# A change to a kernel

A Trainium2 kernel in raw Bass. Each change is traced through the code before it is run; then its result is given, and at the end why.

## The inputs

From the reference program:

~~~python
D_MODEL = 1024
BATCH = 1
SEQ = 256
DEPTH = 1
N_MIXERS = 2
EPS = 1e-5
CONV_WIDTH = 31
CONF_INNER = D_MODEL
SSM_EXPAND = 2
D_INNER = SSM_EXPAND * D_MODEL
SSM_HEAD_DIM = 64
SSM_HEADS = D_INNER // SSM_HEAD_DIM
SSM_GROUPS = 8
SSM_STATE = 128
SSM_CONV = 4
SSD_CHUNK = 128
SSM_CONV_DIM = D_INNER + 2 * SSM_GROUPS * SSM_STATE
SSM_IN_WIDTH = 2 * D_INNER + 2 * SSM_GROUPS * SSM_STATE + SSM_HEADS
N_EXPERTS = 32
TOP_K = 4
D_FF = D_MODEL
SWIGLU_LIMIT = 7.0
SWIGLU_ALPHA = 1.702
MOE_BLOCK = 256
kernel_name = 'hybrid_conformer_mamba2_moe_adaln'
~~~

The reference program's inputs, by name, type and shape:

~~~text
x: float32 [1, 256, 1024]
c: float32 [1, 1024]
ada_w: float32 [1, 1024, 6144]
ada_b: float32 [1, 6144]
mix_norm_g: float32 [1, 1024]
ffn_norm_g: float32 [1, 1024]
conf_pw1_w: float32 [1, 1024, 2048]
conf_pw1_b: float32 [1, 2048]
conf_dw_w: float32 [1, 31, 1024]
conf_dw_b: float32 [1, 1024]
conf_ln_g: float32 [1, 1024]
conf_ln_b: float32 [1, 1024]
conf_pw2_w: float32 [1, 1024, 1024]
conf_pw2_b: float32 [1, 1024]
ssm_in_w: float32 [0, 1024, 6176]
ssm_conv_w: float32 [0, 4, 4096]
ssm_conv_b: float32 [0, 4096]
ssm_dt_bias: float32 [0, 32]
ssm_a_log: float32 [0, 32]
ssm_d: float32 [0, 32]
ssm_norm_g: float32 [0, 2048]
ssm_out_w: float32 [0, 2048, 1024]
router_w: float32 [1, 1024, 32]
router_b: float32 [1, 32]
exp_w1: float32 [1, 32, 1024, 2048]
exp_b1: float32 [1, 32, 2048]
exp_w2: float32 [1, 32, 1024, 1024]
exp_b2: float32 [1, 32, 1024]
final_norm_g: float32 [1024]
~~~

## The kernel

This version passes the check below. Parts that the changes do not touch are left out, as marked.

~~~python
from contextlib import ExitStack
import concourse.bass as bass
from concourse import mybir
F32 = mybir.dt.float32
BF16 = mybir.dt.bfloat16
I32 = mybir.dt.int32
U32 = mybir.dt.uint32
ALU = mybir.AluOpType
ACT = mybir.ActivationFunctionType
AX = mybir.AxisListType
P = 128
EPS = 1e-5
LIMIT = 7.0
ALPHA = 1.702
TOP_K = 4
NARROW = 64
# ... lines 17 to 25 stand in the diff
    E = router_w.shape[2]
    F = exp_w2.shape[2]
    TAPS = dw_w.shape[1]
    PAD = TAPS - 1
    KT = D // P
    TT = T // P
    H = F // 2
    EXTRA = 8
    NCH = 12
    GROUPS = 3
    stream = [("ada", k) for k in range(KT)]
    for t in range(KT):
        stream += [("pw1", t)]
    stream += [("ada", KT + k) for k in range(2 * KT)]
    stream += [("pw2", q) for q in range(4)]
    number = {what: n for n, what in enumerate(stream)}
    CH_EXP = len(stream)
    assert E == 32 and T == 2 * WIDE and D == 1024 and NCH == RING and CH_EXP % RING == 0
    ctx = ExitStack()
    with ctx:
        def sb(name, shape, dt=F32):
# ... lines 47 to 71 stand in the diff
            xT[:, 4 + 2 * n:6 + 2 * n, :].rearrange("p k s -> p (k s)") for n in range(2)]
        glu = sb("glu", [P, 2, T])
        gate4 = glu[:, 0, :].rearrange("p (t r e) -> p t r e", t=TT, r=4)
        gateT4 = glu[:, 1, :]
        onehot = sb("onehot", [P, 2, TT, P])
        onehotT = sb("onehotT", [P, 2, TT, P])
# ... lines 78 to 91 stand in the diff
        cwide = sb("cwide", [P, KT, 32])
        modcol = sb("modcol", [P, GROUPS, 16])
        a1 = sb("a1", [P, KT])
        a2 = sb("a2", [P, KT])
        g1b = sb("g1b", [P, KT])
        b1s = sb("b1s", [3 * E, 2 * F], BF16)
        b1f = sb("b1f", [E, 2 * F])[:, :]
        b2f = sb("b2f", [P, H])
        g2half = sb("g2half", [P, H])
        g2full = sb("g2full", [P, D])
        rw = sb("rw", [P, KT, E])
        rb = sb("rb", [E, 1])
        ident = sb("ident", [P, P])
        mean_of = sb("mean_of", [P, P])
        ones_bf = sb("ones_bf", [P, P], BF16)
        before = sb("before", [P, P], BF16)
# ... lines 108 to 111 left out
        eps = sb("eps", [P, 1])
# ... lines 113 to 136 left out
        fin = sb("fin", [P, TT])
# ... lines 138 to 142 left out
        bank = [ctx.enter_context(nc.psum_tensor(f"bank{n}", [P, 512], F32)) for n in range(8)]
        S_PS = [bank[6:8], bank[4:6]]
        s_x, s_vec, s_dw, s_b1 = sem("x_in"), sem("vec_in"), sem("dw_in"), sem("b1_in")
        s_rw, s_g2b, s_fng, s_out = sem("rw_in"), sem("late_in"), sem("fng_in"), sem("out_done")
        landed = [sem(f"landed{n}") for n in range(RING)]
        used = sem("chunks_used")
        s_const, s_const_v = sem("const_ready"), sem("const_v_ready")
        p_vec, p_dw, p_x, v_vec, v_dw = sem("vec_turned"), sem("dw_turned"), sem("x_turned"), sem("vcol_ready"), sem("dwcol_ready")
        v_xa, v_xv, s_sq, p_st, s_root, s_rstd = (sem(n) for n in
# ... lines 152 to 160 stand in the diff
        p_h2, s_hi, s_rest, s_mid, s_lo = sem("h2_turned"), sem("h_hi"), sem("h_rest"), sem("h_mid"), sem("h_lo")
        s_negm, s_prob, s_mask, p_pos, s_tab = sem("negmax_ready"), sem("prob_ready"), sem("mask_ready"), sem("pos_done"), sem("tables_ready")
        s_h2v, s_lov, s_gate, p_gT, s_gT, p_g2, s_b2g, p_b2, p_x2, s_x2c = (sem(n) for n in
            ("h2_ready_dve", "h_lo_dve", "gate_ready", "gate_turned", "gateT_ready", "g2_spread", "b2g_ready", "b2_done", "x2_turned", "x2_copied"))
        dve = sem("vector_steps")
        pool_s = sem("gpsimd_steps")
        sel_ready, xg_done, xg_ready, oT_done, oT_ready = (sem(n) for n in
            ("select_ready", "gathered", "xg_ready", "onehot_turned", "onehotT_ready"))
        g_clamped, sig_ready, act_ready, aT_done, aT_ready = (sem(n) for n in
            ("g_clamped", "sigmoid_ready", "act_ready", "act_turned", "actT_ready"))
        y_ready, sc_done, acc_done, u_clamped, mid_act = (sem(n) for n in
            ("y_ready", "scattered", "accumulated", "u_clamped", "glu_product"))
        x_sp, x_sel = sem("extra_experts"), sem("extra_selected")
        s_sum, s_ssq, s_fr, s_fin, s_ff = sem("sum_ready"), sem("sumsq_ready"), sem("final_root"), sem("final_scaled"), sem("final_rstd")
        block = ctx.enter_context(nc.Block())
        C0, MG, FG, PB1, DB, LG, LB, PB2, AB = 0, 8, 16, 24, 40, 48, 56, 64, 72
        def w_slot(n):
            return ring[:, n % RING, :]
        def chunk_in(n):
            return landed[n % RING], 16 * (n // RING + 1)
# ... lines 181 to 183 left out
        def either(eng, is_wide, emit):
            with eng.If(is_wide > 0):
                emit(True)
            with eng.Else():
# ... lines 188 to 209 stand in the diff
                if n >= RING:
                    sp.wait_ge(used, n - RING + 1)
                dst = w_slot(n)
                if what == "ada":
                    src = ada_w[0, (k % KT) * P:(k % KT + 1) * P, k // KT * 2048:(k // KT + 1) * 2048]
                elif what == "pw1":
                    dst = dst.rearrange("p (h k n) -> p h k n", h=2, k=KT)
                    src = pw1_v[:, :, :, k * P:(k + 1) * P]
                else:
                    dst = dst.rearrange("p (k n) -> p k n", k=KT)
# ... lines 220 to 225 stand in the diff
                                     exp_b2[0, :, g // 2 * H:(g // 2 + 1) * H]).then_inc(s_g2b, 16)
            w1_rows = exp_w1[0].rearrange("e (k p) n -> e k p n", p=P)
            w2_rows = exp_w2[0].rearrange("e (q a p) n -> e q p a n", p=P, a=2)
            def expert(i, e):
                for q in range(NCH):
                    sp.wait_ge(used, i * NCH + (CH_EXP + q - RING + 1))
                    if q < KT:
                        dst = w_slot(q)
                        src = w1_rows[bass.ds(e, 1), q, :, :].rearrange("e p n -> (e p) n")
                    else:
                        dst = w_slot(q).rearrange("p (a n) -> p a n", a=2)
                        src = w2_rows[bass.ds(e, 1), q - KT, :, :, :].rearrange("e p a n -> (e p) a n")
                    sp.dma_start(dst, src).then_inc(landed[q], 16)
            with sp.Fori(0, E) as e:
                expert(e, e)
            sp.wait_ge(s_tab, 1)
            more = sp.value_load(extras[0:1, 0:1], min_val=0, max_val=EXTRA)
            with sp.If(more > 0):
                sp.wait_ge(x_sp, 1)
                with sp.Fori(0, more) as i:
                    e = sp.value_load(eidx[0:1, bass.ds(i, 1)], min_val=0, max_val=E - 1)
                    expert(i + E, e)
            for t in range(TT):
                sp.wait_ge(s_fin, t + 1)
                sp.dma_start(out[0, t * P:(t + 1) * P, :], acc[:, t, :]).then_inc(s_out, 16)
            sp.wait_ge(s_out, 16 * TT)
        @block.gpsimd
        def _(pool):
            n = [0]
# ... lines 255 to 261 stand in the diff
            pool.wait_ge(pool_s, 3)
            pool.affine_select(out=ident[:, :], in_=ident[:, :], compare_op=ALU.not_equal, fill=1.0,
                               base=0, pattern=[[-1, P]], channel_multiplier=1).then_inc(s_const, 1)
# ... lines 265 to 269 left out
            pool.iota(iota_w[:, :, :], pattern=[[WIDE, 2], [1, WIDE]], base=0, channel_multiplier=0,
                      allow_small_or_imprecise_dtypes=True).then_inc(s_const, 1)
            pool.iota(iota_n[:, :, :], pattern=[[0, 2], [1, NARROW]], base=0, channel_multiplier=0,
# ... lines 273 to 288 stand in the diff
                pool.tensor_tensor(hsplit[:, 2, t, d0:d0 + 512], rest[b], hsplit[:, 1, t, d0:d0 + 512],
                                   ALU.subtract).then_inc(s_lo, 1)
        @block.scalar
        def _(a):
            n = [0]
            def step(ins):
# ... lines 295 to 300 stand in the diff
            a.activation(cact[:, :], vcol[:, C0:C0 + KT], ACT.Silu).then_inc(s_cact, 1)
            for b in range(2):
                a.wait_ge(p_x, b + 1)
                a.activation(xT[:, 2 * b:2 * b + 2, :], bank[2 + b][:, :].rearrange("p (k s) -> p k s", k=2),
                             ACT.Copy).then_inc(v_xa, 1)
            def squares(lo, hi, src):
                return a.activation(scratch[:, lo:hi, :], src[:, lo:hi, :], ACT.Square)
            a.wait_ge(v_xa, 2)
            squares(0, 4, xT).then_inc(s_sq, 1)
            a.wait_ge(v_xv, 2)
            squares(4, 8, xT).then_inc(s_sq, 1)
            def sqrt(k, b):
                a.wait_ge(p_st, k)
                a.wait_ge(s_const_v, 1)
                a.activation(root, bank[b][:, 0:T], ACT.Sqrt, bias=eps[:, 0:1]).then_inc(s_root, 1)
            sqrt(1, 6)
            def modrow_out(g):
# ... lines 318 to 367 stand in the diff
                             bias=vcol[:, LB + k:LB + k + 1]).then_inc(s_silu, 1)
            modrow_out(2)
            for m in range(KT):
                a.wait_ge(p_pw2, m // 2 + 1) if m % 2 == 0 else a.wait_ge(used, number["pw2", m // 2] + 1)
# ... lines 372 to 375 left out
                a.activation(glu[:, m % 2, :], bank[1 + m % 4][:, 0:T], ACT.Identity,
                             scale=modcol[:, 1, m:m + 1], bias=g1b[:, m:m + 1]).then_inc(s_y2, 1)
                if m >= 1:
                    a.wait_ge(s_x2, m)
# ... lines 380 to 386 stand in the diff
                             bias=modcol[:, 1, 8 + k:9 + k]).then_inc(s_h2, 1)
            for b in range(4):
                t, d0 = b // 2, (b % 2) * 512
                a.wait_ge(p_x2, b + 1)
                a.activation(acc[:, t, d0:d0 + 512], bank[1 + b][:, :], ACT.Copy).then_inc(s_x2c, 1)
            a.dma_start(fng, final_g.partition_broadcast(P)).then_inc(s_fng, 16)
            def high(b):
                t, d0 = b // 2, (b % 2) * 512
                a.wait_ge(p_h2, b + 1)
                a.activation(hsplit[:, 0, t, d0:d0 + 512], bank[1 + b][:, :], ACT.Copy).then_inc(s_hi, 1)
# ... lines 397 to 400 left out
            for b in range(4):
                t, d0 = b // 2, (b % 2) * 512
                a.wait_ge(s_rest, b + 1)
                a.activation(hsplit[:, 1, t, d0:d0 + 512], rest[b], ACT.Copy).then_inc(s_mid, 1)
            a.wait_ge(s_negm, 1)
            for t in range(TT):
                a.activation(prob[:, t, :], top[:, t, 0:TOP_K], ACT.Exp, bias=negm[:, t:t + 1],
                             accum_out=psum4[:, t:t + 1]).then_inc(s_prob, 1)
            def xg_out(cnt, b, w):
                a.wait_ge(xg_done, cnt)
                if w:
                    a.activation(xg[:, b, 0:4, :], bank[4][:, :].rearrange("p (k s) -> p k s", k=4), ACT.Copy)
                    a.activation(xg[:, b, 4:8, :], bank[5][:, :].rearrange("p (k s) -> p k s", k=4),
                                 ACT.Copy).then_inc(xg_ready, 1)
                else:
                    a.activation(xg[:, b, :, 0:NARROW], bank[4][:, :].rearrange("p (k s) -> p k s", k=KT),
                                 ACT.Copy).then_inc(xg_ready, 1)
            def oT_out(cnt, b):
                a.wait_ge(oT_done, cnt)
                a.activation(onehotT[:, b, :, :], bank[6][:, 0:TT * P].rearrange("p (t s) -> p t s", t=TT),
                             ACT.Copy).then_inc(oT_ready, 1)
            def sigmoids(i2, w):
                c = H if w else H // 2
                for h in range(2):
                    a.wait_ge(g_clamped, i2 + (h + 1))
                    a.activation(act[:, h * c:(h + 1) * c], g_lim[h][:, 0:c], ACT.Sigmoid,
                                 scale=ALPHA).then_inc(sig_ready, 1)
            def actT_out(i2, w):
                q = 4 if w else 2
                for h in range(2):
                    a.wait_ge(aT_done, i2 + (h + 1))
                    a.activation(actT[:, q * h:q * h + q, :],
                                 bank[5 - h][:, 0:q * P].rearrange("p (q s) -> p q s", q=q),
                                 ACT.Copy).then_inc(aT_ready, 1)
# ... lines 435 to 456 left out
            for t in range(TT):
                a.wait_ge(s_sum, 1)
                a.activation(ring[:, t, 0:D], acc[:, t, :], ACT.Square, accum_out=ssq[:, t:t + 1]).then_inc(s_ssq, 1)
            for t in range(TT):
                a.wait_ge(s_ssq, t + 1)
                a.activation(fin[:, t:t + 1], ssq[:, t:t + 1], ACT.Sqrt, scale=1.0 / D,
                             bias=eps[:, 0:1]).then_inc(s_fr, 1)
        @block.vector
        def _(v):
            n = [0]
            def step(ins):
                n[0] += 1
                ins.then_inc(dve, 1)
                return n[0]
            def link(ins):
                v.wait_ge(dve, step(ins))
            step(v.memset(ones_bf[:, :], 1.0))
            step(v.memset(mean_of[:, :], 1.0 / D))
# ... lines 475 to 481 stand in the diff
            v.wait_ge(dve, n[0])
            v.wait_ge(s_const_v, 1)
# ... lines 484 to 491 stand in the diff
                              bank[4 + b][:, :].rearrange("p (k s) -> p k s", k=2)).then_inc(v_xv, 1)
            v.wait_ge(s_cact, 1)
            v.tensor_copy(cwide[:, :, :], cact[:, :].unsqueeze(2).to_broadcast([P, KT, 32])).then_inc(s_cwide, 1)
            def rstd_out(k):
                v.wait_ge(s_root, k)
                v.reciprocal(rstd, root).then_inc(s_rstd, 1)
                v.wait_ge(s_rstd, k)
            def over_tiles(ap, k):
                return ap.unsqueeze(1).to_broadcast([P, k, T])
            rstd_out(1)
# ... lines 502 to 518 stand in the diff
                v.tensor_tensor(modcol[:, g, :].rearrange("p (j q) -> p j q", j=4), turned,
                                vcol[:, AB + 16 * g:AB + 16 * g + 16].rearrange("p (j q) -> p j q", j=4),
                                ALU.add).then_inc(s_mod, 1)
                v.wait_ge(s_mod, g + 1)
            v.wait_ge(v_vec, 1)
            modulation(0)
            link(v.scalar_tensor_tensor(out=a1[:, :], in0=modcol[:, 0, 8:16], scalar=1.0, in1=vcol[:, MG:MG + KT],
                                        op0=ALU.add, op1=ALU.mult))
# ... lines 527 to 579 stand in the diff
            v.wait_ge(p_g2, 1)
            v.wait_ge(s_g2b, 16 * 5)
            for r in range(2):
                step(v.tensor_tensor(g2full[:, r * H:(r + 1) * H], bank[6 + r][:, :],
                                     g2full[:, r * H:(r + 1) * H], ALU.add))
# ... lines 585 to 590 stand in the diff
            v.wait_ge(s_x2, KT)
            rstd_out(3)
            for q in range(5):
                if q < 4:
                    v.tensor_tensor(hT[:, 2 * q:2 * q + 2, :], xT[:, 2 * q:2 * q + 2, :],
                                    over_tiles(rstd, 2), ALU.mult).then_inc(s_n2, 1)
                if q:
                    k = 2 * q - 1
                    v.wait_ge(s_n2, q)
                    v.tensor_scalar(hT[:, k, :], hT[:, k, :], a2[:, k:k + 1], modcol[:, 1, 8 + k:9 + k],
                                    ALU.mult, ALU.add).then_inc(s_h2v, 1)
            v.wait_ge(s_n2, 4)
            step(v.memset(onehotT[:, 1, :, :], 0.0))
            v.wait_ge(dve, n[0])
            v.tensor_tensor(b2g, b2f[:, :], g2half[:, :], ALU.mult).then_inc(s_b2g, 1)
            v.wait_ge(p_log, 1)
            v.wait_ge(s_rw, 32)
            v.tensor_scalar(logT[:, :], bank[6][0:E, 0:T], rb[:, 0:1], None, ALU.add).then_inc(s_logT, 1)
            v.wait_ge(p_log2, 1)
            link(v.tensor_copy(logit[:, :, :], bank[7][:, 0:TT * E].rearrange("p (t e) -> p t e", t=TT)))
# ... lines 611 to 613 left out
            v.tensor_scalar(negm[:, :], top[:, :, 0], -1.0, None, ALU.mult).then_inc(s_negm, 1)
# ... lines 615 to 629 left out
            def low(b):
                t, d0 = b // 2, (b % 2) * 512
                v.wait_ge(s_mid, b + 1)
                v.tensor_tensor(hsplit[:, 2, t, d0:d0 + 512], rest[b], hsplit[:, 1, t, d0:d0 + 512],
                                ALU.subtract).then_inc(s_lov, 1)
# ... lines 635 to 694 left out
            def activations(i2, w):
# ... lines 696 to 705 left out
                for h in range(2):
                    v.wait_ge(mid_act, i2 + (h + 1))
                    v.wait_ge(sig_ready, i2 + (h + 1))
                    v.tensor_tensor(act[:, h * c:(h + 1) * c], act[:, h * c:(h + 1) * c], u_lim[h][:, 0:c],
                                    ALU.mult).then_inc(act_ready, 1)
            def y_out(w):
                if w:
                    v.tensor_tensor(ysb[:, 0, :], bank[2][:, :], g2full[:, 0:H], ALU.mult)
                    v.tensor_tensor(ysb[:, 1, :], bank[3][:, :], g2full[:, H:], ALU.mult).then_inc(y_ready, 1)
                else:
                    v.tensor_tensor(ysb[:, 0, :], bank[2][:, :], g2half[:, :], ALU.mult).then_inc(y_ready, 1)
            def item(it, j, ws):
                i, i2 = it * UNROLL, it * (2 * UNROLL) + 2 * j
                ch = it * (UNROLL * NCH) + (CH_EXP + NCH * j)
                def select_next(w):
                    v.wait_ge(used, ch - 4)
# ... lines 722 to 725 left out
                def middle(w):
                    v.wait_ge(used, ch + KT)
                    activations(i2, w)
                    v.wait_ge(used, ch + NCH)
# ... lines 730 to 734 left out
            v.tensor_scalar(eidx[:, :], order[0:1, :], -1.0, float(E), ALU.mult, ALU.add).then_inc(x_sp, 1)
# ... lines 736 to 749 left out
            with v.If(more > 0):
                with v.Fori(0, more) as i:
# ... lines 752 to 754 left out
                    v.wait_ge(used, i * NCH + (CH_EXP + E * NCH + KT))
                    activations(i * 2 + 2 * E, True)
                    v.wait_ge(used, i * NCH + (CH_EXP + E * NCH + NCH))
# ... lines 758 to 761 left out
                    v.tensor_copy(most[:, :], eps[:, :]).then_inc(x_sel, 1)
# ... lines 763 to 765 left out
            v.tensor_copy(frstd[:, 0:1], eps[:, :]).then_inc(s_sum, 1)
            v.wait_ge(s_fng, 16)
            for t in range(TT):
                v.wait_ge(s_fr, t + 1)
                v.reciprocal(frstd[:, t:t + 1], fin[:, t:t + 1]).then_inc(s_ff, 1)
                v.wait_ge(s_ff, t + 1)
                v.scalar_tensor_tensor(out=acc[:, t, :], in0=acc[:, t, :], scalar=frstd[:, t:t + 1], in1=fng,
                                       op0=ALU.mult, op1=ALU.mult).then_inc(s_fin, 1)
        @block.tensor
        def _(pe):
            mm, tr = pe.matmul, pe.transpose
# ... lines 777 to 786 stand in the diff
                    ins = tr(bank[2 + k // 2][:, (k % 2) * T + t * P:(k % 2) * T + (t + 1) * P],
                             acc[:, t, k * P:(k + 1) * P], ident[:, :])
                if k % 2:
                    ins.then_inc(p_x, 1)
            def mean(b, src, k):
                return mm(bank[b][:, 0:T], mean_of[:, :], src[:, k, :], start=(k == 0), stop=(k == KT - 1))
            pe.wait_ge(s_const_v, 1)
            for k in range(KT):
                if k % 4 == 0:
                    pe.wait_ge(s_sq, k // 4 + 1)
                ins = mean(6, scratch, k)
            ins.then_inc(p_st, 1)
            def ada(kk):
# ... lines 800 to 809 stand in the diff
                pe.wait_ge(s_row, g + 1)
                if g:
                    pe.wait_ge(s_mod, g)
# ... lines 813 to 838 stand in the diff
                    for k in range(KT):
                        if t == 0 and h == 0:
                            pe.wait_ge(s_h, k + 1)
                        ins = mm(bank[1 + t % 2][:, h * T:(h + 1) * T], w[:, h, k, :], hT[:, k, :],
                                 start=(k == 0), stop=(k == KT - 1))
# ... lines 844 to 890 stand in the diff
                t, d0 = b // 2, (b % 2) * 4
                for k in range(4):
                    ins = tr(bank[1 + b][:, k * P:(k + 1) * P], xT[:, d0 + k, t * P:(t + 1) * P], ident[:, :])
                ins.then_inc(p_x2, 1)
            pe.wait_ge(s_rw, 32)
            for k in range(KT):
                pe.wait_ge(s_h2v if k % 2 else s_h2, k // 2 + 1)
                ins = mm(bank[6][0:E, 0:T], rw[:, k, :], hT[:, k, :], start=(k == 0), stop=(k == KT - 1))
            ins.then_inc(p_log, 1)
            pe.wait_ge(s_logT, 1)
            for t in range(TT):
                ins = tr(bank[7][:, t * E:(t + 1) * E], logT[:, t * P:(t + 1) * P], ident[0:E, 0:E])
            ins.then_inc(p_log2, 1)
            for b in range(4):
                t, d0 = b // 2, (b % 2) * 4
                pe.wait_ge(s_x2c, b + 1)
                for k in range(4):
                    ins = tr(bank[1 + b][:, k * P:(k + 1) * P], hT[:, d0 + k, t * P:(t + 1) * P], ident[:, :])
# ... lines 909 to 915 left out
            mm(pos[:, 2 * E:3 * E], ones_bf[:, :], mask_bf[:, 1, :], start=False, stop=True).then_inc(p_pos, 1)
# ... lines 917 to 942 left out
            def up_bias(b, w):
                for n in range(2):
                    for h in range(2):
                        m, dst = (WIDE, bank[2 * h + n][:, :]) if w else (NARROW, bank[n][64 * h:64 * h + 64, :])
                        mm(dst, bias_of[:, b, 0:m], b1s[:, n * F + h * H:n * F + (h + 1) * H],
                           start=True, stop=False)
            def up(i, b, w, ks):
                for k in ks:
                    wk = arrived(i, k)
                    for n in range(2):
                        for h in range(2):
                            m, dst = (WIDE, bank[2 * h + n][:, :]) if w else (NARROW, bank[n][64 * h:64 * h + 64, :])
# ... lines 955 to 957 left out
            def down(i, i2, w):
# ... lines 959 to 966 left out
                for f in range(KT):
# ... lines 968 to 970 left out
                    for r in range(2):
                        if w:
                            dst, lhsT = bank[2 + r][:, :], actT[:, f, :]
                        else:
                            dst, lhsT = bank[2][64 * r:64 * r + 64, :], actT[:, f % 4, 64 * (f // 4):64 * (f // 4) + 64]
# ... lines 976 to 1065 left out
~~~

## The check

Each version is built for the chip and then run in the instruction-level simulator with its race detector on. The run must end, and the outputs must be finite and agree with the reference within bounds. A version can fail by a data race, a semaphore race, a deadlock, NaN or inf, wrong values, a read of memory that it has not written, or a refusal by the build. The simulator fills memory that was never written with NaN and refuses most reads of bytes that still belong to an earlier tile.

## Change 1, to the kernel above

~~~diff
--- before.py
+++ after.py
@@ -17,9 +17,8 @@
 WIDE = 128
 RING = 12
 UNROLL = 2
-PE_TAPS, PE_TAPS_LAST = 3, 9
-POOL_TAPS, POOL_TAPS_LAST = 12, 10
-DIAGS = PE_TAPS + PE_TAPS_LAST
+SHIFTS = 4
+BLK = 32
 def build_trunk(nc, x, c, ada_w, ada_b, mix_g, ffn_g, pw1_w, pw1_b, dw_w, dw_b, ln_g, ln_b,
                 pw2_w, pw2_b, router_w, router_b, exp_w1, exp_b1, exp_w2, exp_b2, final_g, out):
     T, D = x.shape[1], x.shape[2]
@@ -47,25 +46,20 @@
             return ctx.enter_context(nc.sbuf_tensor(name, shape, dt))
         def sem(name):
             return ctx.enter_context(nc.semaphore(name))
-        def share(t):
-            on_pe = PE_TAPS_LAST if t == KT - 1 else PE_TAPS
-            return on_pe, on_pe + (POOL_TAPS_LAST if t == KT - 1 else POOL_TAPS)
-        diags_to = [sum(share(u)[0] for u in range(t + 1)) for t in range(KT)]
-        def pairs(t):
-            return (share(t)[1] - share(t)[0]) // 2
-        pairs_to = [sum(pairs(u) for u in range(t + 1)) for t in range(KT)]
         ring = sb("ring", [P, RING, 2048])
         xT = sb("xT", [P, KT, T])
         hT = sb("hT", [P, KT, T])
         acc = sb("acc", [P, TT, D])
-        arena = sb("arena", [P, KT * (PAD + T) + KT * T])
-        upad = arena[:, 0:KT * (PAD + T)].rearrange("p (k s) -> p k s", k=KT)
-        conv = arena[:, KT * (PAD + T):].rearrange("p (k s) -> p k s", k=KT)
+        STEPS = (TAPS + SHIFTS - 1) // SHIFTS
+        NB = P // BLK
+        UW = T + STEPS * SHIFTS
+        arena = sb("arena", [P, 2 * NB * UW + KT * T])
+        ushift = arena[:, 0:2 * NB * UW].rearrange("p (b g s) -> p b g s", b=2, g=NB)
+        conv = arena[:, 2 * NB * UW:].rearrange("p (k s) -> p k s", k=KT)
         hsplit = arena[:, 0:3 * TT * D // 2].bitcast(BF16).rearrange("p (a t d) -> p a t d", a=3, t=TT)
         scratch = sb("scratch", [P, KT, T])
         flat = scratch[:, :, :].rearrange("p k s -> p (k s)")
-        diag = flat[:, 0:DIAGS * P].rearrange("p (n c) -> p n c", n=DIAGS)
-        convb = flat[:, DIAGS * P:DIAGS * P + T]
+        taps_w = flat.rearrange("p (b q g c) -> p b q g c", b=2, q=STEPS, g=NB)
         g_lim, u_lim = ([flat[:, (2 * n + h) * H:(2 * n + h + 1) * H] for h in range(2)] for n in range(2))
         b2g = flat[:, 0:H]
         rest = [flat[:, H:2 * H], flat[:, 3 * H:4 * H]] + [
@@ -78,14 +72,17 @@
         vrow = onehot[:, 0, 0, :]
         root, rstd = (onehotT[:, n, :, :].rearrange("p t c -> p (t c)") for n in range(2))
         vcol = sb("vcol", [P, 120])
-        dwcol = sb("dwcol", [P, KT * TAPS])
+        wcol = sb("wcol", [P, 2, STEPS, 16])
+        eye = sb("eye", [P, BLK])
         xg = sb("xg", [P, 2, KT, WIDE])
-        dwrow = xg[:, :, :, :].rearrange("p a k s -> p (a k s)")[0:TAPS, 0:D]
+        xgflat = xg[:, :, :, :].rearrange("p a k s -> p (a k s)")
+        dwrow = xgflat[:, 0:2 * P].rearrange("p (h j c) -> p h j c", h=2, j=SHIFTS)
         act = sb("act", [P, F])
         actT = sb("actT", [P, 8, P])
-        poolsum, products = (xg[:, 1 - n, :, :].rearrange("p (b n a) s -> p b n (a s)", b=2, n=2) for n in range(2))
-        def pair(n):
-            return products[:, n % 2, :, :]
+        ubuf = act[:, 0:2 * T].rearrange("p (b s) -> p b s", b=2)
+        csq = act[:, 2 * T:4 * T].rearrange("p (b s) -> p b s", b=2)
+        lnvar = actT[:, 4:6, :].rearrange("p q c -> p (q c)")
+        stat = onehot[:, :, :, :].rearrange("p b t c -> p (b t c)")
         modrow = actT[:, 0:4, :].rearrange("p q c -> p (q c)")
         ysb = sb("ysb", [P, 2, H])
         cact = sb("cact", [P, KT])
@@ -152,9 +149,11 @@
             ("xT_by_act", "xT_by_dve", "squares_ready", "stat_ready", "root_ready", "rstd_ready"))
         s_cact, s_cwide, s_b1f, s_acc_free = sem("cact_ready"), sem("cwide_ready"), sem("b1_split"), sem("acc_free")
         s_row, p_row, s_mod, s_h = sem("modrow_ready"), sem("modrow_turned"), sem("mod_ready"), sem("h_ready")
-        s_glu, s_u, s_diag, p_taps, g_taps, s_prod, g_added = (sem(n) for n in
-            ("glu_ready", "u_ready", "diag_ready", "pe_taps_done", "pool_taps_done", "product_ready", "product_added"))
-        s_conv, s_cent, s_silu = sem("conv_ready"), sem("centred"), sem("silu_ready")
+        s_glu, s_u, s_sv, s_sa, s_tapw, p_taps, s_pad = (sem(n) for n in
+            ("glu_ready", "u_ready", "u_shifted_by_dve", "u_shifted_by_act", "tap_weights_ready", "pe_taps_done", "pads_zeroed"))
+        s_conv, s_csq, s_stat, s_m2, s_var = (sem(n) for n in
+            ("conv_ready", "conv_squared", "sums_ready", "mean_squared", "variance_ready"))
+        s_cent, s_silu, s_eye = sem("centred"), sem("silu_ready"), sem("eye_ready")
         s_nrm = sem("ln_normed")
         p_pw2, s_y2, s_x2, s_n2, s_h2 = sem("pw2_done"), sem("y_scaled"), sem("x2_ready"), sem("x2_normed"), sem("h2_ready")
         p_log, s_logT, p_log2, s_logit = sem("logitsT_done"), sem("logT_ready"), sem("logits_done"), sem("logit_ready")
@@ -188,22 +187,7 @@
                 emit(False)
         @block.sync
         def _(sp):
-            def row(v, at, k):
-                sp.dma_start(vrow[at:at + k, :], v.rearrange("(r b) -> r b", b=P)).then_inc(s_vec, 16)
             sp.dma_start(acc[:, :, :], x[0].rearrange("(t p) d -> p t d", p=P)).then_inc(s_x, 16)
-            row(c[0], C0, 8)
-            row(mix_g[0], MG, 8)
-            row(ffn_g[0], FG, 8)
-            row(pw1_b[0], PB1, 16)
-            row(dw_b[0], DB, 8)
-            row(ln_g[0], LG, 8)
-            row(ln_b[0], LB, 8)
-            row(pw2_b[0], PB2, 8)
-            row(ada_b[0], AB, 48)
-            sp.dma_start(dwrow, dw_w[0]).then_inc(s_dw, 16)
-            sp.dma_start(rw[:, :, :], router_w[0].rearrange("(k p) e -> p k e", p=P)).then_inc(s_rw, 16)
-            sp.dma_start(b1f, exp_b1[0]).then_inc(s_b1, 16)
-            sp.dma_start(rb[:, :], router_b[0].rearrange("(e a) -> e a", a=1)).then_inc(s_rw, 16)
             pw1_v = pw1_w[0].rearrange("(k p) (h n) -> p h k n", p=P, h=2)
             pw2_v = pw2_w[0].rearrange("(k p) n -> p k n", p=P)
             for n, (what, k) in enumerate(stream):
@@ -220,6 +204,9 @@
                     src = pw2_v[:, :, k * 256:(k + 1) * 256]
                 sp.dma_start(dst, src).then_inc(landed[n % RING], 16)
                 if n == RING - 1:
+                    sp.dma_start(rw[:, :, :], router_w[0].rearrange("(k p) e -> p k e", p=P)).then_inc(s_rw, 16)
+                    sp.dma_start(rb[:, :], router_b[0].rearrange("(e a) -> e a", a=1)).then_inc(s_rw, 16)
+                    sp.dma_start(b1f, exp_b1[0]).then_inc(s_b1, 16)
                     sp.dma_start(g2full[:, :], ada_b[0, 5 * D:6 * D].partition_broadcast(P)).then_inc(s_g2b, 16)
                     for g in range(4):
                         sp.dma_start(b2f[g * E:(g + 1) * E, :],
@@ -255,7 +242,7 @@
             def step(ins):
                 n[0] += 1
                 ins.then_inc(pool_s, 1)
-            added = [0]
+            pool.memset(dwrow, 0.0).then_inc(s_pad, 1)
             step(pool.memset(ident[:, :], 0.0))
             step(pool.memset(pick[:, :, :], 0.0))
             step(pool.memset(before[:, :], 1.0))
@@ -273,16 +260,7 @@
                       allow_small_or_imprecise_dtypes=True).then_inc(s_const, 1)
             pool.iota(iota_e[:, :], pattern=[[1, E]], base=0, channel_multiplier=0,
                       allow_small_or_imprecise_dtypes=True).then_inc(s_const, 1)
-            for t in range(KT):
-                sums = poolsum[:, t % 2, :, :]
-                for m in range(1, pairs(t)):
-                    pool.wait_ge(s_prod, 2 * (pairs_to[t] - (pairs(t) - 1 - m)))
-                    if m > 1:
-                        pool.wait_ge(g_added, added[0])
-                    pool.tensor_tensor(sums, sums, pair(added[0]), ALU.add).then_inc(g_added, 1)
-                    added[0] += 1
-                pool.wait_ge(g_added, added[0])
-                pool.tensor_tensor(sums[:, 0, :], sums[:, 0, :], sums[:, 1, :], ALU.add).then_inc(g_taps, 1)
+            pool.memset(ushift, 0.0).then_inc(s_pad, 1)
             for b in (0, 2):
                 t, d0 = b // 2, (b % 2) * 512
                 pool.wait_ge(s_mid, b + 1)
@@ -295,6 +273,24 @@
                 n[0] += 1
                 ins.then_inc(act_s, 1)
                 return n[0]
+            def row(v, at, k):
+                a.dma_start(vrow[at:at + k, :], v.rearrange("(r b) -> r b", b=P)).then_inc(s_vec, 16)
+            row(c[0], C0, 8)
+            row(mix_g[0], MG, 8)
+            row(ffn_g[0], FG, 8)
+            row(pw1_b[0], PB1, 16)
+            row(dw_b[0], DB, 8)
+            row(ln_g[0], LG, 8)
+            row(ln_b[0], LB, 8)
+            row(pw2_b[0], PB2, 8)
+            row(ada_b[0], AB, 48)
+            a.wait_ge(s_pad, 1)
+            for q in range(STEPS):
+                there = min(SHIFTS, TAPS - SHIFTS * q)
+                for h in range(2):
+                    a.dma_start(dwrow[16 * q:16 * q + 16, h, 0:there, :],
+                                dw_w[0, SHIFTS * q:SHIFTS * q + there, h * 512:(h + 1) * 512].rearrange(
+                                    "j (g c) -> g j c", c=BLK)).then_inc(s_dw, 16)
             a.wait_ge(p_vec, 1)
             a.activation(vcol[:, :], bank[0][:, 0:120], ACT.Copy).then_inc(v_vec, 1)
             a.wait_ge(v_vec, 1)
@@ -318,50 +314,41 @@
                 a.wait_ge(used, number["ada", g * KT + KT - 1] + 1)
                 if g:
                     a.wait_ge(p_row, g)
-                a.activation(modrow, bank[7][:, :], ACT.Copy).then_inc(s_row, 1)
+                a.activation(modrow, bank[7 - g % 2][:, :], ACT.Copy).then_inc(s_row, 1)
             modrow_out(0)
-            def diagonals(t):
+            def shifts_act(t):
+                a.wait_ge(s_u, t + 1)
                 if t >= 2:
                     a.wait_ge(p_taps, t - 1)
-                for m in range(share(t)[0]):
-                    s = (t % 2) * PE_TAPS + m
-                    a.activation(diag[:, s, :], ident[:, :], ACT.Copy,
-                                 scale=dwcol[:, t * TAPS + m:t * TAPS + m + 1]).then_inc(s_diag, 1)
-            made = [0]
-            def tap_products(t):
-                a.wait_ge(s_u, t + 1)
+                for j, g in ((2, 2), (2, 3), (3, 0), (3, 1), (3, 2), (3, 3)):
+                    ins = a.activation(ushift[BLK * j:BLK * j + BLK, t % 2, g, PAD - j:PAD - j + T],
+                                       ubuf[BLK * g:BLK * g + BLK, t % 2, :], ACT.Copy)
+                ins.then_inc(s_sa, 1)
+            def conv_out(t):
+                a.wait_ge(p_taps, t + 1)
+                a.activation(conv[:, t, :], bank[3 + t % 2][:, 0:T], ACT.Identity,
+                             bias=vcol[:, DB + t:DB + t + 1]).then_inc(s_conv, 1)
                 if t >= 2:
-                    a.wait_ge(s_conv, t - 1)
-                lo, hi = share(t)
-                for m in range(lo, hi, 2):
-                    if m == lo:
-                        dst = poolsum[:, t % 2, :, :]
-                    else:
-                        if made[0] >= 2:
-                            a.wait_ge(g_added, made[0] - 1)
-                        dst = pair(made[0])
-                        made[0] += 1
-                    for n in range(2):
-                        a.activation(dst[:, n, :], upad[:, t, m + n:m + n + T], ACT.Copy,
-                                     scale=dwcol[:, t * TAPS + m + n:t * TAPS + m + n + 1]).then_inc(s_prod, 1)
-            a.wait_ge(v_dw, 1)
-            a.wait_ge(s_b1f, 5)
-            diagonals(0)
+                    a.wait_ge(s_stat, t - 1)
+                a.activation(csq[:, t % 2, :], bank[3 + t % 2][:, 0:T], ACT.Square,
+                             bias=vcol[:, DB + t:DB + t + 1]).then_inc(s_csq, 1)
+            a.wait_ge(s_pad, 2)
             for t in range(KT):
                 a.wait_ge(used, number["pw1", t] + 1)
                 if t >= 2:
                     a.wait_ge(s_u, t - 1)
                 a.activation(glu[:, t % 2, :], bank[1 + t % 2][:, T:2 * T], ACT.Sigmoid,
                              bias=vcol[:, PB1 + 8 + t:PB1 + 9 + t]).then_inc(s_glu, 1)
-                tap_products(t)
-                if t + 1 < KT:
-                    diagonals(t + 1)
+                shifts_act(t)
+                if t:
+                    conv_out(t - 1)
+            a.activation(fin[:, 0:1], eps[:, :], ACT.Sqrt)
+            conv_out(KT - 1)
+            a.wait_ge(p_st, 2)
+            a.activation(lnvar, bank[5][:, 0:T], ACT.Square).then_inc(s_m2, 1)
+            a.wait_ge(s_var, 1)
+            a.activation(root, lnvar, ACT.Sqrt, bias=eps[:, 0:1]).then_inc(s_root, 1)
             modrow_out(1)
-            a.wait_ge(p_taps, KT)
-            for q in range(4):
-                a.wait_ge(s_cent, q + 1)
-                squares(2 * q, 2 * q + 2, conv).then_inc(s_sq, 1)
-            sqrt(3, 6)
             for k in range(KT):
                 a.wait_ge(s_nrm, k // 2 + 1)
                 a.activation(conv[:, k, :], conv[:, k, :], ACT.Silu, scale=vcol[:, LG + k:LG + k + 1],
@@ -380,7 +367,7 @@
                     squares(m - 1, m, xT).then_inc(s_sq, 1)
             a.wait_ge(s_x2, KT)
             squares(KT - 1, KT, xT).then_inc(s_sq, 1)
-            sqrt(4, 5)
+            sqrt(3, 5)
             for k in range(0, KT, 2):
                 a.wait_ge(s_n2, k // 2 + 1)
                 a.activation(hT[:, k, :], hT[:, k, :], ACT.Identity, scale=a2[:, k:k + 1],
@@ -475,7 +462,6 @@
             step(v.memset(slot[:, :, :], -1.0))
             step(v.memset(gate[:, :, :], 0.0))
             step(v.memset(bsel[:, :], 0.0))
-            step(v.memset(upad[:, :, 0:PAD], 0.0))
             v.memset(ysb[:, :, :], 0.0).then_inc(y_ready, 1)
             step(v.memset(wide[:, :], 0))
             v.memset(eps[:, :], EPS).then_inc(s_const_v, 1)
@@ -484,8 +470,8 @@
             v.wait_ge(s_const, 7)
             for b in range(3):
                 step(v.tensor_copy(bsel[E * b:E * b + E, 0:E], ident[0:E, 0:E]))
-            v.wait_ge(p_dw, 1)
-            v.tensor_copy(dwcol[:, :], bank[1][:, 0:KT * TAPS]).then_inc(v_dw, 1)
+            v.tensor_reduce(eye[:, :], ident[:, :].rearrange("p (j c) -> p c j", j=SHIFTS), AX.X, ALU.add
+                            ).then_inc(s_eye, 1)
             for b in range(2):
                 v.wait_ge(p_x, b + 3)
                 v.tensor_copy(xT[:, 4 + 2 * b:6 + 2 * b, :],
@@ -502,17 +488,6 @@
             v.wait_ge(v_xa, 2)
             v.wait_ge(v_xv, 2)
             link(v.tensor_tensor(hT[:, :, :], xT[:, :, :], over_tiles(rstd, KT), ALU.mult))
-            r1 = flat[0:E, :]
-            v.wait_ge(s_b1, 16)
-            v.tensor_copy(b1s[0:E, :], b1f).then_inc(s_b1f, 1)
-            v.wait_ge(s_b1f, 1)
-            v.tensor_tensor(r1, b1f, b1s[0:E, :], ALU.subtract).then_inc(s_b1f, 1)
-            v.wait_ge(s_b1f, 2)
-            v.tensor_copy(b1s[E:2 * E, :], r1).then_inc(s_b1f, 1)
-            mid = b1f.bitcast(BF16)[:, 0:2 * F]
-            v.tensor_copy(mid, r1).then_inc(s_b1f, 1)
-            v.wait_ge(s_b1f, 4)
-            v.tensor_tensor(b1s[2 * E:3 * E, :], r1, mid, ALU.subtract).then_inc(s_b1f, 1)
             def modulation(g):
                 v.wait_ge(p_row, g + 1)
                 turned = bank[0][:, :].rearrange("p (q j r) -> p j q r", q=4, j=4)[:, :, :, 0]
@@ -527,53 +502,71 @@
             for k in range(KT):
                 v.tensor_scalar(hT[:, k, :], hT[:, k, :], a1[:, k:k + 1], modcol[:, 0, k:k + 1],
                                 ALU.mult, ALU.add).then_inc(s_h, 1)
+            v.wait_ge(p_dw, 1)
+            v.tensor_copy(wcol[:, :, :, :], bank[1][:, 0:2 * P].rearrange("p (h q g) -> p h q g", h=2, q=STEPS)
+                          ).then_inc(v_dw, 1)
+            v.wait_ge(v_dw, 1)
+            v.wait_ge(s_eye, 1)
+            def tap_weights(t):
+                if t >= 2:
+                    v.wait_ge(p_taps, t - 1)
+                at = NB * (t % 4)
+                v.tensor_tensor(taps_w[:, t % 2, :, :, :],
+                                wcol[:, t // 4, :, at:at + NB].unsqueeze(3).to_broadcast([P, STEPS, NB, BLK]),
+                                eye[:, :].unsqueeze(1).unsqueeze(1).to_broadcast([P, STEPS, NB, BLK]),
+                                ALU.mult).then_inc(s_tapw, 1)
             def gated(t):
                 v.wait_ge(s_glu, t + 1)
-                v.scalar_tensor_tensor(out=upad[:, t, PAD:], in0=bank[1 + t % 2][:, 0:T],
+                if t >= 2:
+                    v.wait_ge(s_sa, t - 1)
+                v.scalar_tensor_tensor(out=ubuf[:, t % 2, :], in0=bank[1 + t % 2][:, 0:T],
                                        scalar=vcol[:, PB1 + t:PB1 + t + 1], in1=glu[:, t % 2, :],
                                        op0=ALU.add, op1=ALU.mult).then_inc(s_u, 1)
-            def taps(t):
-                sums = [conv[:, t, :], convb]
-                last = [0, 0]
+            def shifts_dve(t):
                 v.wait_ge(s_u, t + 1)
-                v.wait_ge(dve, n[0])
-                for m in range(share(t)[1], TAPS):
-                    s = m % 2
-                    w = dwcol[:, t * TAPS + m:t * TAPS + m + 1]
-                    src = upad[:, t, m:m + T]
-                    if not last[s]:
-                        last[s] = step(v.tensor_scalar(sums[s], src, w, vcol[:, DB + t:DB + t + 1] if s else 0.0,
-                                                       ALU.mult, ALU.add))
-                    else:
-                        v.wait_ge(dve, last[s])
-                        last[s] = step(v.scalar_tensor_tensor(out=sums[s], in0=src, scalar=w, in1=sums[s],
-                                                              op0=ALU.mult, op1=ALU.add))
-                    if t and m == share(t)[1] + 5:
-                        others_taps(t - 1)
-                v.wait_ge(dve, n[0])
-                link(v.tensor_tensor(sums[0], sums[0], sums[1], ALU.add))
-            def others_taps(t):
-                v.wait_ge(p_taps, t + 1)
-                link(v.tensor_tensor(conv[:, t, :], conv[:, t, :], bank[3 + t % 2][:, 0:T], ALU.add))
-                v.wait_ge(g_taps, t + 1)
-                v.tensor_tensor(conv[:, t, :], conv[:, t, :], poolsum[:, t % 2, 0, :], ALU.add).then_inc(s_conv, 1)
+                if t >= 2:
+                    v.wait_ge(p_taps, t - 1)
+                for j, g in [(j, g) for j in range(2) for g in range(NB)] + [(2, 0), (2, 1)]:
+                    ins = v.tensor_copy(ushift[BLK * j:BLK * j + BLK, t % 2, g, PAD - j:PAD - j + T],
+                                        ubuf[BLK * g:BLK * g + BLK, t % 2, :])
+                ins.then_inc(s_sv, 1)
+            def sums(t):
+                v.wait_ge(s_conv, t + 1)
+                v.wait_ge(s_csq, t + 1)
+                if t == 0:
+                    v.tensor_copy(stat[:, 0:T], conv[:, 0, :])
+                    v.tensor_copy(stat[:, T:2 * T], csq[:, 0, :]).then_inc(s_stat, 1)
+                else:
+                    v.wait_ge(s_stat, t)
+                    v.tensor_tensor(stat[:, 0:T], stat[:, 0:T], conv[:, t, :], ALU.add)
+                    v.tensor_tensor(stat[:, T:2 * T], stat[:, T:2 * T], csq[:, t % 2, :], ALU.add).then_inc(s_stat, 1)
+            v.wait_ge(s_pad, 2)
+            tap_weights(0)
             for t in range(KT):
                 gated(t)
-                taps(t)
-            others_taps(KT - 1)
-            v.wait_ge(p_st, 2)
-            v.wait_ge(s_conv, KT)
-            for q in range(4):
+                shifts_dve(t)
+                if t + 1 < KT:
+                    tap_weights(t + 1)
+                if t:
+                    sums(t - 1)
+            sums(KT - 1)
+            def centre(q):
                 v.tensor_tensor(conv[:, 2 * q:2 * q + 2, :], conv[:, 2 * q:2 * q + 2, :],
                                 over_tiles(bank[5][:, 0:T], 2), ALU.subtract).then_inc(s_cent, 1)
-            modulation(1)
-            link(v.tensor_tensor(g1b[:, :], modcol[:, 1, 0:8], vcol[:, PB2:PB2 + KT], ALU.mult))
-            v.wait_ge(s_root, 2)
+            v.wait_ge(p_st, 2)
+            centre(0)
+            v.wait_ge(s_m2, 1)
+            v.tensor_tensor(lnvar, bank[5][:, T:2 * T], lnvar, ALU.subtract).then_inc(s_var, 1)
+            centre(1)
+            rstd_out(2)
+            centre(2)
+            centre(3)
             v.wait_ge(s_cent, 4)
-            rstd_out(2)
             for q in range(4):
                 v.tensor_tensor(conv[:, 2 * q:2 * q + 2, :], conv[:, 2 * q:2 * q + 2, :],
                                 over_tiles(rstd, 2), ALU.mult).then_inc(s_nrm, 1)
+            modulation(1)
+            link(v.tensor_tensor(g1b[:, :], modcol[:, 1, 0:8], vcol[:, PB2:PB2 + KT], ALU.mult))
             modulation(2)
             link(v.scalar_tensor_tensor(out=a2[:, :], in0=modcol[:, 2, 0:8], scalar=1.0, in1=vcol[:, FG:FG + KT],
                                         op0=ALU.add, op1=ALU.mult))
@@ -585,6 +578,17 @@
             v.wait_ge(dve, n[0])
             for r in range(2):
                 step(v.tensor_copy(g2half[64 * r:64 * r + 64, :], g2full[64 * r:64 * r + 64, r * H:(r + 1) * H]))
+            r1 = xgflat[0:E, :]
+            v.wait_ge(s_b1, 16)
+            v.tensor_copy(b1s[0:E, :], b1f).then_inc(s_b1f, 1)
+            v.wait_ge(s_b1f, 1)
+            v.tensor_tensor(r1, b1f, b1s[0:E, :], ALU.subtract).then_inc(s_b1f, 1)
+            v.wait_ge(s_b1f, 2)
+            v.tensor_copy(b1s[E:2 * E, :], r1).then_inc(s_b1f, 1)
+            mid = b1f.bitcast(BF16)[:, 0:2 * F]
+            v.tensor_copy(mid, r1).then_inc(s_b1f, 1)
+            v.wait_ge(s_b1f, 4)
+            v.tensor_tensor(b1s[2 * E:3 * E, :], r1, mid, ALU.subtract).then_inc(s_b1f, 1)
             for m in range(KT):
                 v.wait_ge(s_y2, m + 1)
                 v.tensor_tensor(xT[:, m, :], xT[:, m, :], glu[:, m % 2, :], ALU.add).then_inc(s_x2, 1)
@@ -777,10 +781,6 @@
             pe.wait_ge(s_const, 7)
             pe.wait_ge(s_vec, 16 * 9)
             tr(bank[0][:, 0:120], vrow[0:120, :], ident[0:120, 0:120]).then_inc(p_vec, 1)
-            pe.wait_ge(s_dw, 16)
-            for k in range(KT):
-                ins = tr(bank[1][:, k * TAPS:(k + 1) * TAPS], dwrow[:, k * P:(k + 1) * P], ident[0:TAPS, 0:TAPS])
-            ins.then_inc(p_dw, 1)
             pe.wait_ge(s_x, 16)
             for k in range(KT):
                 for t in range(TT):
@@ -800,10 +800,10 @@
                 g, k = kk // KT, kk % KT
                 n = number["ada", kk]
                 pe.wait_ge(*chunk_in(n))
-                if k == 0 and g:
-                    pe.wait_ge(s_row, g)
+                if k == 0 and g == 2:
+                    pe.wait_ge(s_row, 1)
                 for j in range(4):
-                    ins = mm(bank[7][32 * j:32 * j + 32, :], cwide[:, k, :], w_slot(n)[:, 512 * j:512 * j + 512],
+                    ins = mm(bank[7 - g % 2][32 * j:32 * j + 32, :], cwide[:, k, :], w_slot(n)[:, 512 * j:512 * j + 512],
                              start=(k == 0), stop=(k == KT - 1))
                 ins.then_inc(used, 1)
             def turn_row(g):
@@ -813,26 +813,33 @@
                 for q in range(4):
                     ins = tr(bank[0][:, q * P:(q + 1) * P], modrow[:, q * P:(q + 1) * P], ident[:, :])
                 ins.then_inc(p_row, 1)
+            pe.wait_ge(s_dw, 16 * 2 * STEPS)
+            for h in range(2):
+                ins = tr(bank[1][:, h * P:(h + 1) * P], dwrow[:, h, :, :].rearrange("p j c -> p (j c)"), ident[:, :])
+            ins.then_inc(p_dw, 1)
             pe.wait_ge(s_cwide, 1)
             pe.wait_ge(v_vec, 1)
-            pe.wait_ge(v_dw, 1)
             for k in range(KT):
                 ada(k)
             turn_row(0)
             def taps(t):
-                pe.wait_ge(s_u, t + 1)
-                pe.wait_ge(s_diag, diags_to[t])
+                pe.wait_ge(s_tapw, t + 1)
+                pe.wait_ge(s_sv, t + 1)
+                pe.wait_ge(s_sa, t + 1)
                 if t >= 2:
-                    pe.wait_ge(s_conv, t - 1)
-                last = share(t)[0] - 1
-                for m in range(last + 1):
-                    ins = mm(bank[3 + t % 2][:, 0:T], diag[:, (t % 2) * PE_TAPS + m, :], upad[:, t, m:m + T],
-                             start=(m == 0), stop=(m == last))
+                    pe.wait_ge(s_csq, t - 1)
+                for q in range(STEPS):
+                    for g in range(NB):
+                        ins = mm(bank[3 + t % 2][BLK * g:BLK * g + BLK, 0:T], taps_w[:, t % 2, q, g, :],
+                                 ushift[:, t % 2, g, SHIFTS * q:SHIFTS * q + T],
+                                 start=(q == 0), stop=(q == STEPS - 1))
                 ins.then_inc(p_taps, 1)
             for t in range(KT):
                 n = number["pw1", t]
                 pe.wait_ge(*chunk_in(n))
                 w = w_slot(n).rearrange("p (h k n) -> p h k n", h=2, k=KT)
+                if t == 0:
+                    pe.wait_ge(v_dw, 1)
                 if t >= 2:
                     pe.wait_ge(s_u, t - 1)
                 for h in range(2):
@@ -844,47 +851,47 @@
                 ins.then_inc(used, 1)
                 if t:
                     taps(t - 1)
-            for k in range(8):
+            ada(KT)
+            ada(KT + 1)
+            taps(KT - 1)
+            ada(KT + 2)
+            ada(KT + 3)
+            pe.wait_ge(s_stat, KT)
+            mm(bank[5][:, :], mean_of[:, :], stat, start=True, stop=True).then_inc(p_st, 1)
+            for k in range(4, KT):
                 ada(KT + k)
-            taps(KT - 1)
-            for k in range(8, KT):
-                ada(KT + k)
-            for k in range(KT):
-                pe.wait_ge(s_conv, k + 1)
-                ins = mean(5, conv, k)
-            ins.then_inc(p_st, 1)
-            turn_row(1)
             for k in range(4):
                 ada(2 * KT + k)
-            pe.wait_ge(s_root, 1)
-            for k in range(KT):
-                pe.wait_ge(s_sq, 2 + k // 2 + 1)
-                ins = mean(6, scratch, k)
-            ins.then_inc(p_st, 1)
+            turn_row(1)
             for k in range(4, KT):
                 ada(2 * KT + k)
-            for m in range(KT):
+            def pw2(m, k):
+                w = w_slot(number["pw2", m // 2]).rearrange("p (k n) -> p k n", k=KT)
+                return mm(bank[1 + m % 4][:, 0:T], w[:, k, (m % 2) * P:(m % 2 + 1) * P], conv[:, k, :],
+                          start=(k == 0), stop=(k == KT - 1))
+            pe.wait_ge(*chunk_in(number["pw2", 0]))
+            for k in range(KT):
+                pe.wait_ge(s_silu, k + 1)
+                first_y = pw2(0, k)
+                second_y = pw2(1, k)
+            first_y.then_inc(p_pw2, 1)
+            second_y.then_inc(used, 1)
+            for m in range(2, KT):
                 if m == 2:
                     turn_row(2)
                     pe.wait_ge(s_root, 2)
                     for r in range(2):
                         ins = mm(bank[6 + r][:, :], pick[:, r, :], modrow, start=True, stop=True)
                     ins.then_inc(p_g2, 1)
-                n = number["pw2", m // 2]
                 if m % 2 == 0:
-                    pe.wait_ge(*chunk_in(n))
-                w = w_slot(n).rearrange("p (k n) -> p k n", k=KT)
+                    pe.wait_ge(*chunk_in(number["pw2", m // 2]))
                 if m >= 4:
                     pe.wait_ge(s_y2, m - 3)
                 for k in range(KT):
-                    if m == 0:
-                        pe.wait_ge(s_silu, k + 1)
-                    ins = mm(bank[1 + m % 4][:, 0:T], w[:, k, (m % 2) * P:(m % 2 + 1) * P], conv[:, k, :],
-                             start=(k == 0), stop=(k == KT - 1))
+                    ins = pw2(m, k)
                 ins.then_inc(used if m % 2 else p_pw2, 1)
-            pe.wait_ge(s_cent, 4)
             for k in range(KT):
-                pe.wait_ge(s_sq, 6 + k + 1)
+                pe.wait_ge(s_sq, 2 + k + 1)
                 ins = mean(5, scratch, k)
             ins.then_inc(p_st, 1)
             for b in range(4):
~~~

### Trace

1. Hunks, in order.
 - Constants: tap shares give way to `SHIFTS = 4`, `BLK = 32`.
 - Buffers: `upad`, `diag`, `convb`, `dwcol`, `poolsum` go. `ushift` (arena), `taps_w` (scratch), `wcol`, `eye`, `ubuf`/`csq` (in `act`), `lnvar` (in `actT`), `stat` (in `onehot`) come; `dwrow` (in `xg`) takes a new shape.
 - Semaphores: `s_sv, s_sa, s_tapw, s_pad, s_csq, s_stat, s_m2, s_var, s_eye` come.
 - Sync: vector rows move to the scalar queue; `rw`, `rb`, `b1f` load after chunk 11.
 - GpSimd: two memsets replace the tap sums.
 - Scalar: 9 row and 16 tap loads, `shifts_act`, `conv_out`, variance steps; modrow from `bank[7 - g % 2]`.
 - Vector: `eye`, `wcol`, `tap_weights`, `shifts_dve`, `sums`, `centre`; the b1 split moves and uses `xgflat`.
 - Tensor: new transposes, 32-column tap matmuls, one mean matmul of `stat`, interleaved first pw2 pair, renumbered `s_sq`.

2. Geometry. TAPS=31, PAD=30, STEPS=8, NB=4, UW=288. `ushift` is 2*4*288=2304 words; arena is 4352 against 4336. `taps_w` is 2*8*4*32=2048 words, exactly scratch. `csq` ends at 1024 = F; `lnvar` takes actT rows 4:6, beside modrow 0:4. Growth is about 56 words per partition; the total cannot be formed.

3. Is the convolution right? Shift j puts u at columns 30-j, so row block j at column s+4q holds the padded input at s+4q+j, which is tap 4q+j. The widest read ends at 28+256=284, inside 288; column 283 for j=3 is zero from `pool.memset(ushift, 0.0)`. Tap 31 (q=7, j=3) does not exist; `there` is 3 and `dwrow` was zeroed, so its weight is 0.

4. Weights. `dwrow` row 16q+g, half h, columns (j c). Transposed, bank1 holds [32j+c, 128h+16q+g], which `"p (h q g)"` matches. Tile t uses h=t//4 and blocks 4*(t%4)..+3: t=0 gives 0..3, t=5 gives h=1, 4..7, t=7 gives 12..15. `eye` is 1 where p%32==c, so each lhsT sums the four shifts. Operands have three free dimensions at most.

5. Accumulation. Each g writes its own quadrant of `bank[3 + t % 2]` with `start=(q == 0)`. Four open groups sit in one bank. By the Trainium skill's PSUM page, groups in different quadrants are independent, so no clear crosses.

6. Loads. Scalar waits `s_pad` 1 before writing `dwrow`; 16 DMAs give 256, and PE waits `16 * 2 * STEPS` = 256. The full sum means all landed. Rows: 9*16, as waited. `s_rw` still gets 32 and `s_b1` 16.

7. Bank 1 is read by DVE into `wcol`. PE waits `v_dw` before pw1 at t=0. Could that cycle? DVE needs p_row 1 and p_dw, both issued earlier by PE. No cycle.

8. Conv loop.
 - t=0: sigmoid, `gated`, six scalar copies, ten vector copies; `s_u`, `s_sa`, `s_sv` become 1. PE taps(0) runs after pw1(1).
 - t=2: `gated` waits s_sa 1; shifts wait p_taps 1 on both engines; `tap_weights(2)`, called at t=1, waits p_taps 1. Scalar conv_out(1) waits p_taps 2.
 - t=7: taps(7) waits s_sa 8, s_sv 8, s_csq 6; the last comes from conv_out(5) at scalar t=6. conv_out(7) waits s_stat 6, from sums(5) at vector t=6.
 Slots alternate, and each rewrite has its wait. `ubuf` reads on DVE are ordered before rewrites through `s_sv`, which PE `taps` waits, and `p_taps`, which DVE waits in `tap_weights(t)` before `gated(t)`. Nothing circular appears.

9. `stat` covers `vrow`. The row transpose precedes p_vec and v_vec, and DVE has waited v_vec. In `sums` the first add lacks an increment, but the second follows in FIFO and carries `s_stat`, which the next trip waits. The sum needs s_conv and s_csq, so `csq` slots are live when read; t=0 uses copies, so no stale accumulation.

10. Modrow banks. ada(8..15) use bank 6: its earlier sqrt read is ordered through s_root, s_h. ada(16) on bank 7 waits `s_row` 1. turn_row(1) needs s_row 2, after scalar's variance steps, which need p_st 2; PE issues that before ada(12). `used` rises in stream order, so loads proceed.

11. Statistics. `mm(bank[5][:, :], mean_of, stat)` gives mean in 0:T and mean square in T:2T, 512 columns, one bank. `lnvar` becomes mean squared, then the difference, via s_m2, s_var, s_root 2. Counts: p_st 1,2,3; s_root 1,2,3; `sqrt(3,5)` agrees. s_sq: 2 then 8, and PE waits 2+k+1.

12. Who touches bank 5 after p_st 2? Scalar waits `p_st, 2` and runs Square on `bank[5][:, 0:T]`. Vector waits `p_st, 2` and runs `centre(0)`, reading the same columns. Nothing orders the two; only later does DVE wait s_m2. The PSUM page says ScalarE-read against VectorE-read of one bank and quadrant raises `PSUM_COLLISION` on silicon. No written byte is involved, so this is no ordinary data race; whether the simulator's check counts read against read is not settled by the printed lines. It stays open as the one real suspicion.

13. Tail. Nrm waits s_cent 4. pw2(0) and pw2(1) go to banks 1 and 2 with separate groups; `first_y` raises p_pw2, `second_y` raises used. m=2: turn_row(2) needs s_row 3, reached after the silus. Banks 6 and 7 are free by s_row 2 and 3. The removed `s_cent` wait on PE is covered by s_nrm, then s_silu.

14. b1 split. `r1 = xgflat[0:E, :]` is 2048 wide and overlaps `dwrow`, whose readers ended before p_dw, which DVE waited. `mid` overwrites `b1f` only after s_b1f 2. Later DVE increments follow it in FIFO, ahead of the experts. The scalar wait on s_b1f 5 protected `flat`, no longer used there. Removed g_added, s_diag, s_prod have no printed waiter left.

15. Legality. Scalar copies move 32-partition blocks to another quadrant with aligned starts; the Trainium skill does not forbid this. No two-input vector operation mixes start quadrants.

16. Weighing: dataflow, counts and values hold throughout. The riskiest access is the shared read of bank 5 in step 12, a hardware hazard between two reads; if the check counts it, the result is B. The riskiest new write, `ushift`, is closed by `v.wait_ge(p_taps, t - 1)` and its scalar twin. The forecast is a pass, with that reservation.

Verdict before the run: it passes the check (chance of passing: 63 in 100).

### Result

The version failed with a data race.

~~~text
PsumBankConflict: PSUM bank conflict (core 0): Activation READ(bank5) and the earlier DVE READ(bank5) both use PSUM bank 5, partitions 0-31, and nothing orders them: the earlier instruction is DVE instruction #141 and engine Activation is only synchronized with DVE instructions through #140.
Prior Instruction I-1134 : DVE TensorTensor wait:S[stat_ready]>=2 out=[dt.float32@arena_set+2304:[[4352, 128], [1, 512]]] in=[dt.float32@arena_set+2304:[[4352, 128], [1, 512]], dt.float32@bank5_set:[[512, 128], [0, 2], [1, 256]]] op=AluOpType.subtract  update:S[centred]++1
Current Instruction I-553 : ACT Activation wait:S[stat_ready]>=2 out=[dt.float32@actT_set+512:[[1024, 128], [1, 256]]] in=[dt.float32@bank5_set:[[512, 128], [1, 256]], 0, 1, 0] func=ActivationFunctionType.Square  update:S[mean_squared]++1
~~~

## Trying a fix

Step 12 found this: I-553 is the scalar Square reading `bank5`, and I-1134, DVE #141, is `centre(0)`; Activation knows DVE only through #140. Moving `centre(0)` behind the existing `s_m2` wait supplies the missing order without another semaphore.

~~~diff
--- before.py
+++ after.py
@@ -555,7 +555,7 @@
                                 over_tiles(bank[5][:, 0:T], 2), ALU.subtract).then_inc(s_cent, 1)
             v.wait_ge(p_st, 2)
-            centre(0)
             v.wait_ge(s_m2, 1)
             v.tensor_tensor(lnvar, bank[5][:, T:2 * T], lnvar, ALU.subtract).then_inc(s_var, 1)
+            centre(0)
             centre(1)
             rstd_out(2)
~~~

All vector reads of bank 5 now follow the scalar Square through `s_m2`; the following scalar `Sqrt` reads `lnvar`, not PSUM. No cycle arises, because Square needs only `p_st`, and `s_cent` still reaches 4 before normalising. The other printed bank readers are ordered by `s_glu`, `s_csq` or `s_row`. What weighs against a pass is a later fault that this early stop hid, such as the moved b1 split or left-out lines. Chance of passing: 82 in 100.

The patched version passed the check.

The passing run confirms that the unordered pair is closed; the patched version was not run on a chip. The patch cures the fault: it only moves `centre(0)` behind the Square and the `lnvar` subtract. A scalar wait for `s_cent` 1 before the Square would also order them. The forecast's "All vector reads of bank 5" is too wide: the earlier `tensor_copy` into `xT` from `bank[4 + b]` reads bank 5 before the Square. Its list of three semaphores is too short as well: the vector copy of bank 1 into `wcol`, for one, is ordered before the sigmoid's read of that bank through `v_dw`, which the tensor engine awaits before it writes the bank again.

## Why change 1 failed

The deciding rule is on the Trainium skill's PSUM page: two different engines may not access one bank and quadrant at once, two reads included. Results on a chip would suffer too when the reads overlap, since colliding readers mostly get wrong data. This kernel on a chip: not run. Before change 1, Scalar squared the centred `conv` in SBUF and took its root from bank 6, so it did not read bank 5 beside the centring.

The trace in hindsight. Step 12 found the exact pair and the right rule, then left it open: "whether the simulator's check counts read against read is not settled by the printed lines." The run settles that it does. The rule it had just cited was already enough to count the pair as a fault on silicon.

Step 16 then ranked an unordered collision below a pass, although no line closed it. Step 11 listed the counts of `p_st` and the chain through `s_m2`, which was true but said nothing of order between the two readers of the mean.

The recounted sizes and semaphore values hold: 4352 against 4336 words in step 2, with growth of 56, and 256 for `s_dw` in step 6. The patched version changes none of them.

To carry over. When a change lets two of TensorE, ScalarE and VectorE access the same PSUM bank and quadrant, look for a wait, or a chain of waits, that orders the two accesses; without one, count it as a conflict even if both only read.
